# A change to a kernel

A Trainium2 kernel in Tile. Each change is traced through the code before it is run; then its result is given, and at the end why.

## The inputs

From the reference program:

~~~python
D_MODEL = 1024
BATCH = 1
SEQ = 2048
DEPTH = 1
DEC_BATCH = 8
DEC_SEQ = 1
PAST_LEN = 1024
PAGE_SIZE = 128
HEAD_DIM = 128
HEADS_PER_GROUP = 4
GROUPS = ((128, 1), (512, 4), (2048, 16))
N_GROUPS = len(GROUPS)
N_HEADS = N_GROUPS * HEADS_PER_GROUP
ATTN_QKV = N_HEADS * HEAD_DIM
ATTN_OUT = HEADS_PER_GROUP * HEAD_DIM
CONV_CH = D_MODEL // 2
CONV_WIDTH = 31
ALPHA = (2.0 * DEPTH) ** 0.25
BETA = (8.0 * DEPTH) ** -0.25
LN_EPS = 1e-5
NEG = -1e30
IN_SIZES = (ATTN_QKV, ATTN_QKV, ATTN_QKV, ATTN_OUT, 2 * CONV_CH, CONV_CH, D_MODEL, D_MODEL)
IN_COLS = sum(IN_SIZES)
SPLIT_POINTS = tuple(int(s) for s in np.cumsum(IN_SIZES)[:-1])
kernel_name = "hybrid_dilated_swa_conformer_conv_decode_step"
_first_inputs = setup_inputs
_narrow_inputs = setup_inputs
~~~

The reference program's inputs, by name, type and shape:

~~~text
x_prompt: float32 [1, 2048, 1024]
x_sample: float32 [8, 1, 1024]
c_prompt: float32 [1, 1024]
c_sample: float32 [8, 1024]
cache_kv_w128: float32 [8, 128, 2, 4, 128]
cache_kv_w512: float32 [8, 512, 2, 4, 128]
cache_kv_w2048: float32 [8, 1024, 2, 4, 128]
state_conv: float32 [8, 30, 512]
w_c: float32 [1024, 3072]
b_c: float32 [3072]
w_in: float32 [1024, 8704]
b_in: float32 [8704]
conv_w: float32 [31, 512]
conv_b: float32 [512]
conv_norm_g: float32 [512]
conv_norm_b: float32 [512]
w_pa: float32 [512, 1024]
w_pb: float32 [512, 1024]
w_o: float32 [1024, 1024]
ln_g: float32 [1024]
ln_b: float32 [1024]
~~~

## The kernel

This version passes the check below. Parts that the changes do not touch are left out, as marked.

~~~python
import math
from contextlib import ExitStack
import concourse.bass as bass
import concourse.tile as tile
from concourse import mybir
from concourse._compat import with_exitstack
F32 = mybir.dt.float32
F32R = mybir.dt.float32r
AF = mybir.ActivationFunctionType
OP = mybir.AluOpType
AX = mybir.AxisListType
PSUM = bass.MemoryType.PSUM
DRAM = bass.MemoryType.DRAM
P = 128
D = 1024
L = 2048
NB = 8
T = L + NB
KT = D // P
GROUPS = ((128, 1), (512, 4), (2048, 16))
NKEY = (128, 128, 64)
ALPHA = 2.0 ** 0.25
EPS = 1e-5
QSC = 128.0 ** -0.5
BIG = 1e30
UNITS = ((0, 0, 512), (1, 0, 512), (2, 0, 512), (3, 0, 256), (3, 256, 264))
C_Q, C_K, C_V, C_GA, C_UA, C_UG, C_GB, C_MA, C_MB = 0, 12, 24, 36, 40, 44, 48, 52, 60
K_ID, K_TB, K_SB, K_OH, K_END = 0, 128, 384, 707, 771
def slope(g, j):
    return 2.0 ** (-8.0 * (4 * g + j + 1) / 12.0)
def f32(ap):
    return ap.bitcast(F32)
@with_exitstack
def hybrid_layer(ctx: ExitStack, tc: tile.TileContext, I, O):
    nc = tc.nc
    ctx.enter_context(tc.manual_schedule())
    PE, ACT, DVE, POOL = nc.tensor, nc.scalar, nc.vector, nc.gpsimd
    def ld(out, in_):
        nc.sync.dma_start(out, in_)
    clock = {"pe": 0.0, "dve": 0.0}
    def cost(ap, per=1.17, fix=60):
        n = 1
        for s in ap.shape[1:]:
            n *= s
        clock["dve"] += (fix + per * n) / 1000.0
    def vts(out, a, s1, s2, op0, op1=None):
        cost(out, 0.8)
        if op1 is None:
            DVE.tensor_scalar(out, a, s1, None, op0=op0)
        else:
            DVE.tensor_scalar(out, a, s1, s2, op0=op0, op1=op1)
    def vtt(out, a, b, op):
        cost(out)
        DVE.tensor_tensor(out, a, b, op=op)
    def vstt(out, a, s, b, op0, op1):
        cost(out)
        DVE.scalar_tensor_tensor(out, a, s, b, op0=op0, op1=op1)
    def vred(out, a, op, negate=False):
        cost(a)
        DVE.tensor_reduce(out, a, axis=AX.X, op=op, negate=negate)
    def vcopy(out, a):
        cost(out, 1.0)
        DVE.tensor_copy(out, a)
    post = []
    def later(fn):
        post.append(fn)
    def flush():
        fns, post[:] = post[:], []
        for fn in fns:
            fn()
    cst = ctx.enter_context(tc.tile_pool(name="cst", bufs=1))
    hp = ctx.enter_context(tc.tile_pool(name="hp", bufs=1))
    dp = ctx.enter_context(tc.tile_pool(name="dp", bufs=1, space=DRAM))
    wa = ctx.enter_context(tc.tile_pool(name="wa", bufs=2))
    psA_cm = tc.tile_pool(name="psA", bufs=1, space=PSUM)
    psA = psA_cm.__enter__()
    def ps(tag, shape=(P, 512)):
        bufs = {"pm": 3, "S": 2, "PT": 2, "U": 1}[tag]
        return psA.tile(list(shape), F32, name="ps_" + tag, tag=tag, bufs=bufs)
    kc = cst.tile([P, K_SB], F32, name="kc")
    ld(kc, I["consts"][:, :K_SB])
    ident = kc[:, K_ID:K_ID + P]
    tab = kc[:, K_TB:K_TB + 256]
    mhalf = cst.tile([P, 1], F32, name="mhalf")
    DVE.memset(mhalf, -0.5)
    orow = [dp.tile([L, 3, 130], F32, name=f"orow{j}") for j in range(4)]
    og_d = dp.tile([4, P, T], F32, name="og_d")
    cg_d = dp.tile([4, P, T], F32, name="cg_d")
    tm_d = dp.tile([8, P, T], F32, name="tm_d")
    tn_d = dp.tile([8, P, T], F32, name="tn_d")
    smp_d = dp.tile([3, 3, 32, P], F32, name="smp_d")
    gate_d = dp.tile([9, D], F32, name="gate_d")
    def h_tiles(x):
        return [hp.tile([P, KT, 512 if c < 3 else 520], F32R, name=f"h{c}{x}", tag=f"h{c}{x}") for c in range(4)]
    raws, wts = {}, {}
    def w_load(col):
        r = wa.tile([P, 1056], F32, name="raw", tag="raw")[:, :D].rearrange("p (k n) -> p k n", n=P)
        ld(r, I["w_in"][:, col * P:(col + 1) * P].rearrange("(k p) n -> p k n", p=P))
        raws[col] = r
    def w_split(col):
        r = raws.pop(col)
        wH = wa.tile([P, KT, P], F32R, name="wH", tag="wH")
        wL = wa.tile([P, 1056], F32R, name="wL", tag="wL")[:, :D].rearrange("p (k n) -> p k n", n=P)
        ACT.activation(wH, r, AF.Copy)
        POOL.tensor_tensor(wL, r, f32(wH), op=OP.subtract)
        wts[col] = (wH, wL)
    seq = [("ma", 0, 0)]
# ... lines 108 to 119 left out
    n_mid = len(seq)
    seq += [("gb", 2, 0), ("gb", 3, 0)]
    def col_of(t):
        kind, a, b = t
        if kind in "qkv":
            return {"q": C_Q, "k": C_K, "v": C_V}[kind] + 4 * a + b
        return {"ga": C_GA, "ua": C_UA, "ug": C_UG, "gb": C_GB, "ma": C_MA, "mb": C_MB}[kind] + a
    st_cm = tc.tile_pool(name="st", bufs=1, side="right")
    st = st_cm.__enter__()
    ctok = st.tile([9, D], F32, name="ctok", tag="ctok")
    nc.scalar.dma_start(ctok[0:1, :], I["c_prompt"])
    nc.scalar.dma_start(ctok[1:9, :], I["c_sample"])
    def big(name):
        return st.tile([P, D], F32, name=name, tag="big", bufs=12)
    order = [(h, k) for h in range(2) for k in range(KT)]
    wcs, xs = {}, {}
    def wc_load(half, kt):
        wcs[half, kt] = big("wc")
        ld(wcs[half, kt], I["w_c"][kt * P:(kt + 1) * P, half * D:(half + 1) * D])
    def x_load(tt):
        xs[tt] = big("xs")
        ld(xs[tt], I["x_prompt"][0, tt * P:(tt + 1) * P, :])
    for hk in order[:12]:
        wc_load(*hk)
    bnat = st.tile([92, P], F32, name="bnat")
    nc.scalar.dma_start(bnat[0:68, :], I["b_in"].rearrange("(n p) -> n p", p=P))
    nc.scalar.dma_start(bnat[68:92, :], I["b_c"].rearrange("(n p) -> n p", p=P))
    cwn = st.tile([34, 512], F32, name="cwn")
    nc.scalar.dma_start(cwn[0:31, :], I["conv_w"])
    for r, nm in enumerate(("conv_b", "conv_norm_g", "conv_norm_b")):
        nc.scalar.dma_start(cwn[31 + r:32 + r, :], I[nm].rearrange("(o n) -> o n", o=1))
    cT = cst.tile([P, KT, 9], F32, name="cT")
    cHL = st.tile([P, KT, 18], F32R, name="cHL")
    pc = ps("PT", (P, KT, 9))
    for kt in range(KT):
# ... lines 155 to 158 left out
    bT = cst.tile([P, 92], F32, name="bT")
# ... lines 160 to 162 left out
    hbT = cst.tile([P, 68], F32, name="hbT")
    DVE.tensor_scalar(hbT, bT[:, 0:68], 0.5, None, op0=OP.mult)
    qbT = cst.tile([P, 12], F32, name="qbT")
    DVE.tensor_scalar(qbT, bT[:, 0:12], QSC, None, op0=OP.mult)
    cwT = cst.tile([P, 4, 34], F32, name="cwT")
    pw = ps("U", (P, 4, 34))
    for i in range(4):
        PE.transpose(pw[:, i, :], cwn[:, i * P:(i + 1) * P], ident[:34, :34])
    DVE.tensor_copy(cwT, pw)
    cgb = cst.tile([P, 4, 2], F32, name="cgb")
    DVE.tensor_scalar(cgb, cwT[:, :, 32:34], 0.5, None, op0=OP.mult)
    cgb4 = cst.tile([P, 4, 2], F32, name="cgb4")
    DVE.tensor_scalar(cgb4, cwT[:, :, 32:34], 0.25, None, op0=OP.mult)
    wcH = hp.tile([P, 4, D], F32R, name="wcH", tag="h3H")
    wcL = hp.tile([P, 4, D], F32R, name="wcL", tag="h3L")
    modT = [cst.tile([P, KT, 9], F32, name=f"modT{h}") for h in range(2)]
    for h in range(2):
        pmod = [ps("S", (18, 512)) for _ in range(2)]
        for kt in range(KT):
            i = h * KT + kt
            w = wcs.pop((h, kt))
            H, Lo = wcH[:, i % 4, :], wcL[:, i % 4, :]
            ACT.activation(H, w, AF.Copy)
            (POOL if i % 3 == 2 else DVE).tensor_tensor(Lo, w, f32(H), op=OP.subtract)
            if i + 12 < len(order):
                wc_load(*order[i + 12])
            if i == 4:
                w_load(col_of(seq[0]))
                for tt in range(4):
                    x_load(tt)
            for n in range(2):
                ns = slice(n * 512, (n + 1) * 512)
                PE.matmul(pmod[n], cHL[:, kt, :], H[:, ns], start=kt == 0, stop=False, skip_group_check=True)
                PE.matmul(pmod[n][0:9], cHL[:, kt, 0:9], Lo[:, ns], start=False, stop=kt == KT - 1, skip_group_check=True)
        mrow = st.tile([18, D], F32, name="mrow", tag="ctok")
        DVE.tensor_copy(mrow[:, 0:512], pmod[0])
        ACT.activation(mrow[:, 512:D], pmod[1], AF.Copy)
        pt = ps("PT", (P, KT, 18))
        for kt in range(KT):
            PE.transpose(pt[:, kt, :], mrow[:, kt * P:(kt + 1) * P], ident[:18, :18])
        bias = bT[:, 68 + KT * h:68 + KT * (h + 1)][:, :, None].to_broadcast([P, KT, 9])
        DVE.scalar_tensor_tensor(modT[h], pt[:, :, 0:9], float(h), bias, op0=OP.add, op1=OP.add)
        DVE.tensor_tensor(modT[h], modT[h], pt[:, :, 9:18], op=OP.add)
    shT, s1T = modT
    for tt in range(4, 12):
        x_load(tt)
    w_split(col_of(seq[0]))
    w_load(col_of(seq[1]))
    hH, hL = h_tiles("H"), h_tiles("L")
    def h_step(c, kt):
        px = ps(("S", "PT")[kt % 2])
        for i in range(4):
            PE.transpose(px[:, i * P:(i + 1) * P], xs[4 * c + i][:, kt * P:(kt + 1) * P], ident)
        H, Lo = hH[c][:, kt, 0:512], hL[c][:, kt, 0:512]
        tmp = st.tile([P, 512], F32, name="htmp", tag="htmp", bufs=3)
        DVE.tensor_scalar(tmp, px, s1T[:, kt, 0:1], shT[:, kt, 0:1], op0=OP.mult, op1=OP.add)
        ACT.activation(H, tmp, AF.Copy)
        (POOL if kt % 2 else DVE).tensor_tensor(Lo, tmp, f32(H), op=OP.subtract)
        if kt == KT - 1:
            for i in range(4):
                xs.pop(4 * c + i)
    def h_samples():
        xsm = st.tile([9, D], F32, name="xsm", tag="ctok")[:NB]
        ld(xsm, I["x_sample"].rearrange("b s d -> b (s d)"))
        px = ps("U", (P, KT, NB))
        for kt in range(KT):
            PE.transpose(px[:, kt, :], xsm[:, kt * P:(kt + 1) * P], ident[:NB, :NB])
        tmp = st.tile([P, KT, NB], F32, name="hs")
        DVE.tensor_tensor(tmp, px, s1T[:, :, 1:9], op=OP.mult)
        DVE.tensor_tensor(tmp, tmp, shT[:, :, 1:9], op=OP.add)
        ACT.activation(hH[3][:, :, 512:520], tmp, AF.Copy)
        DVE.tensor_tensor(hL[3][:, :, 512:520], tmp, f32(hH[3][:, :, 512:520]), op=OP.subtract)
    sqkv = {n: cst.tile([P, 3, 32], F32, name="s" + n) for n in "qkv"}
    sga = cst.tile([P, 4, NB], F32, name="sga")
    us = cst.tile([P, 4, NB], F32, name="us")
    oT = cst.tile([P, 4, NB], F32, name="oT")
    def products(p, col, c, n0, n, kt):
        wH, wL = wts[col]
        for x, (a, b) in enumerate(((wH, hH), (wH, hL), (wL, hH))):
            PE.matmul(p[:, :n], a[:, kt, :], b[c][:, kt, n0:n0 + n], start=kt == 0 and x == 0, stop=kt == KT - 1 and x == 2)
    pend = []
    def settle():
        fns, pend[:] = pend[:], []
        for fn in fns:
            fn()
    def unit(col, c, n0, n, ev, late=False):
        p = ps("pm")
        for kt in range(KT):
            products(p, col, c, n0, n, kt)
        clock["pe"] += 24 * n / 2400.0
        settle()
        if late:
            pend.append(lambda: ev(p, c, n0, n))
        else:
            ev(p, c, n0, n)
    def permuted(dst, g, c, n0, n):
        if g == 0:
            return dst[:, c * 512 + n0:c * 512 + n0 + n]
        if g == 1:
            v = dst.rearrange("p (r c i) -> p r c i", r=4, c=4)
            return v[:, :, c, n0 // 4:(n0 + n) // 4].rearrange("p r i -> p i r")
        v = dst.rearrange("p (r i) -> p r i", r=16)
        t0 = c * 512 + n0
        return v[:, :, t0 // 16:(t0 + n) // 16].rearrange("p r i -> p i r")
    def ev_qkv(kind, g, j, dst):
        idx = 4 * g + j
        col = {"q": C_Q, "k": C_K, "v": C_V}[kind] + idx
        bias = qbT[:, idx:idx + 1] if kind == "q" else bT[:, col:col + 1]
        sc = QSC if kind == "q" else 1.0
        def ev(p, c, n0, n):
            npr = min(n, 512 * (c + 1) - 512 * c - n0)
            src = p[:, :npr]
            if g:
                src = src.rearrange("p (i r) -> p i r", r=4 if g == 1 else 16)
            ACT.activation(permuted(dst, g, c, n0, npr), src, AF.Identity, bias=bias, scale=sc)
            if n > npr:
                ACT.activation(sqkv[kind].rearrange("p g (b j) -> p g b j", j=4)[:, g, :, j], p[:, npr:n], AF.Identity,
                               bias=bias, scale=sc)
        return ev
    def ev_merge(dst_d, d, col, pool, tag="ev", bufs=2):
        def ev(p, c, n0, n):
            e = pool.tile([P, 512], F32, name="ev", tag=tag, bufs=bufs)
            ACT.activation(e[:, :n], p[:, :n], AF.Tanh, bias=hbT[:, col:col + 1], scale=0.5)
            later(lambda: ld(dst_d[d, :, c * 512 + n0:c * 512 + n0 + n], e[:, :n]))
        return ev
    def ev_ga(j, pool, otp):
        col = C_GA + j
        def ev(p, c, n0, n):
            npr = min(n, 512 - n0)
            th = pool.tile([P, 512], F32, name="th", tag="th", bufs=1)
            ACT.activation(th[:, :n], p[:, :n], AF.Tanh, bias=hbT[:, col:col + 1], scale=0.5)
            e = pool.tile([P, 512], F32, name="ev", tag="ev", bufs=2)
            ACT.activation(e[:, :n], p[:, :n], AF.Identity, bias=bT[:, col:col + 1])
            if n > npr:
                vstt(sga[:, j, :], th[:, npr:n], 1.0, e[:, npr:n], OP.add, OP.mult)
            po = otp(c, n0, npr)
            vtt(e[:, :npr], e[:, :npr], po, OP.mult)
            vstt(e[:, :npr], th[:, :npr], 1.0, e[:, :npr], OP.add, OP.mult)
            later(lambda: ld(og_d[j, :, c * 512 + n0:c * 512 + n0 + npr], e[:, :npr]))
        return ev
    def batches(g):
        if g == 0:
            return [[(n, n > 0) for n in range(2 * b, 2 * b + 2)] for b in range(8)]
        if g == 1:
            out = [[(4 * r, False) for r in range(4)]]
            for c in range(1, 4):
                for r in (0, 2):
                    out.append([(4 * r + c, True), (4 * (r + 1) + c, True)])
            return out
        return [[(r, False) for r in range(4 * b, 4 * b + 4)] for b in range(4)]
    def orow_ap(g, j, blks):
        b0, nb = blks[0][0], len(blks)
        if g == 0:
            return orow[j][:].rearrange("(n q) g x -> q n g x", q=P)[:, b0:b0 + nb, g, :]
        if g == 1:
            v = orow[j][:].rearrange("(c q r) g x -> c q r g x", c=4, r=4)
            r0, c0 = b0 // 4, b0 % 4
            return v[c0, :, r0:r0 + nb, g, :]
        return orow[j][:].rearrange("(q r) g x -> q r g x", r=16)[:, b0:b0 + nb, g, :]
    def attention(g, j, hi, Q, K, V):
# ... lines 323 to 325 left out
        def segs(blks):
            o, s = [], 0
            for b, prev in blks:
                o.append((b, prev, s))
                s += 2 if prev else 1
            return o
        def s_qk(i):
            S = ps("S", (P, 4, P))
# ... lines 334 to 338 left out
            X = ra.tile([P, 4, P], F32, name="X", tag="X", bufs=2)
            mz = ra.tile([P, 4, 2], F32, name="mz", tag="mz", bufs=4)
# ... lines 341 to 356 left out
        def s_tr(i):
            X, mz = stt[i]
            ns = sum(2 if p else 1 for _, p in bts[i])
            pt = ps("PT", (P, 4, P))
            for s in range(ns):
                PE.transpose(pt[:, s, :], X[:, s, :], ident)
            clock["pe"] += 0.11 * ns
            Y = ra.tile([P, 4, P], F32, name="Y", tag="Y", bufs=2)
            ACT.activation(Y[:, :ns, :], pt[:, :ns, :], AF.Copy)
            stt[i][0] = Y
        def s_pv(i):
            Y, mz = stt.pop(i)
            nb = len(bts[i])
            U = ps("U", (P, 4, P))
# ... lines 371 to 376 left out
            Uo = ra.tile([P, 4, 130], F32, name="Uo", tag="Uo", bufs=2)
# ... lines 378 to 391 left out
    def kv_out(which, g, j, r0, nr):
        if g == 0:
            return O["kv_w128_prompt"][0, :, which, j, :][:, None, :]
        if g == 1:
            return O["kv_w512_prompt"][0, :, which, j, :].rearrange("(i r) d -> i r d", r=4)[:, r0:r0 + nr, :]
        return O["kv_w2048_prompt"][0, :, which, j, :].rearrange("(i r) d -> i r d", r=16)[:, r0:r0 + nr, :]
    def k_rows(g, j, K):
        grp = {0: [[15]], 1: [[3, 7, 11, 15]], 2: [list(range(4 * i, 4 * i + 4)) for i in range(4)]}[g]
        for i, bl in enumerate(grp):
            pt = ps("PT", (P, 4, P))
            for s, b in enumerate(bl):
                PE.transpose(pt[:, s, :], K[:, b * P:(b + 1) * P], ident)
            Y = ra.tile([P, 4, P], F32, name="Y", tag="Y", bufs=2)
            nb = len(bl)
            vcopy(Y[:, :nb, :], pt[:, :nb, :])
            later(lambda Y=Y, i=i, nb=nb: ld(kv_out(0, g, j, 4 * i if g == 2 else 0, nb), Y[:, :nb, :]))
            yield
    def v_rows(g, j, vT, V):
        for i in range(4):
            pt = ps("PT", (P, 4, P))
            for s in range(4):
                PE.transpose(pt[:, s, :], vT[:, (4 * i + s) * P:(4 * i + s + 1) * P], ident)
            vcopy(V[:, 4 * i:4 * i + 4, :], pt)
            if i % 2:
                if i == 3:
                    bl = {0: slice(15, 16), 1: slice(3, 16, 4), 2: slice(0, 16)}[g]
                    later(lambda: ld(kv_out(1, g, j, 0, {0: 1, 1: 4, 2: 16}[g]), V[:, bl, :]))
                yield
    def combiner(j, bufs, pool):
        ov = orow[j][:].rearrange("(n q) g x -> q n (g x)", q=P)
        part = {}
        def load(c):
            o = bufs[c % 2].rearrange("p (n g x) -> p n g x", n=4, g=3)
            ld(o.rearrange("p n g x -> p n (g x)"), ov[:, 4 * c:4 * c + 4, :])
            part[c] = o
        def work(c):
            o = part[c]
            sm = pool.tile([P, 32], F32, name="cs", tag="cs", bufs=2)
            M, R = sm[:, 0:4], sm[:, 4:8]
            F = sm[:, 8:20].rearrange("p (n g) -> p n g", g=3)
            Z = sm[:, 20:32].rearrange("p (n g) -> p n g", g=3)
# ... lines 433 to 445 left out
        def out(c, n0, npr):
            po = ps("S")
            for i in range(npr // P):
                PE.transpose(po[:, i * P:(i + 1) * P], part[c][:, n0 // P + i, 0, 0:P], ident)
            clock["pe"] += 0.44
            return po[:, :npr]
        return load, work, out
    lane = []
    done = set()
    def mark(gen, *names):
        yield from gen
        done.update(names)
    def step_lane():
        while lane:
            try:
                next(lane[0])
                return True
            except StopIteration:
                lane.pop(0)
        return False
    def guard(name):
        while name not in done:
            flush()
            assert step_lane() or name in done, name
    conv_lane = []
    def ga_tile(i, j, bufs, pool, ticks):
        load, work, out = combiner(j, bufs, pool)
        ev = ev_ga(j, pool, out)
        load(0)
        load(1)
        for k, (c, n0, n) in enumerate(UNITS):
# ... lines 477 to 486 left out
    def conv_step():
        while conv_lane:
            try:
                next(conv_lane[0])
                return True
            except StopIteration:
                conv_lane.pop(0)
        if ("conv", 3) in done and "tail" not in done:
            done.add("tail")
            lane.append(mark(conv_samples(), "csamp"))
            lane.append(conv_norm())
        return False
    def tick():
        flush()
        step_lane()
        if "csamp" in done:
            step_lane()
        clock["dve"] = max(clock["dve"], clock["pe"] - 8)
        while clock["dve"] < clock["pe"]:
            if not conv_step():
                break
    def prefetch(i, k):
        if k == 1 and i + 1 < len(seq):
            w_split(col_of(seq[i + 1]))
            if i + 2 < len(seq):
                w_load(col_of(seq[i + 2]))
    col = col_of(seq[0])
    ev = ev_merge(tm_d, 0, col, st, "htmp", 3)
    steps = [(c, kt) for c in range(4) for kt in range(KT)]
    AHEAD = 3
    for s in range(len(steps) + AHEAD):
        if s < len(steps):
            h_step(*steps[s])
            if s == KT - 1:
                for tt in range(12, 16):
                    x_load(tt)
            if s == 2 * KT:
                h_samples()
        if s >= AHEAD:
            c, kt = steps[s - AHEAD]
            parts = [(n0, n) for cc, n0, n in UNITS if cc == c]
            if kt == 0:
                pcur = [ps("pm") for _ in parts]
            for p, (n0, n) in zip(pcur, parts):
                products(p, col, c, n0, n, kt)
            if kt == KT - 1:
                flush()
                for p, (n0, n) in zip(pcur, parts):
                    ev(p, c, n0, n)
                prefetch(0, c)
    flush()
    st_cm.__exit__(None, None, None)
    ra_cm = tc.tile_pool(name="ra", bufs=2, side="right")
    ra = ra_cm.__enter__()
    hd = {n: ra.tile([P, L], F32, name="hd_" + n, tag="hd_" + n, bufs=1) for n in ("k0", "k1", "q", "v")}
    Vn = ra.tile([P, 16, P], F32, name="hd_V", tag="hd_V", bufs=1)
    for i in range(1, n_attn):
        kind, a, b = seq[i]
        col = col_of(seq[i])
# ... lines 546 to 568 left out
        for k, (c, n0, n) in enumerate(UNITS):
# ... lines 570 to 584 left out
    r4 = ctx.enter_context(tc.tile_pool(name="r4", bufs=1, side="right"))
    rb_cm = tc.tile_pool(name="rb", bufs=1, side="right")
    rb = rb_cm.__enter__()
    stg = rb.tile([P, 2 * D], F32, name="stg")
    ys = {}
    def ytile(i, dt=F32):
        return r4.tile([P, 2112], dt, name=f"y{i}", tag=f"y{i}")
    def evt(tag="ev", bufs=2):
        return r4.tile([P, 528], F32, name=tag, tag=tag, bufs=bufs)
    def rows_bcast(ap, n):
        return ap.rearrange("(o n) -> o n", o=1).to_broadcast([n, ap.shape[0]])
    def s_attn():
        y2, y3 = ytile(2), ytile(3)
        nat = [y2[:32, 384 * n:384 * (n + 1)].rearrange("p (g d) -> p g d", g=3) for n in range(3)]
        SC = y2[:, 1152:1248].rearrange("p (g r) -> p g r", g=3)
        PT = y2[:, 1248:1344].rearrange("p (g r) -> p g r", g=3)
        Sr = y2[:32, 1344:1667]
        SB = y2[:32, 1667:1990]
        ms = y2[:32, 1990:1998]
        OH = y2[:, 2000:2064].rearrange("p (b m) -> p b m", b=NB)
        ld(SB, I["consts"][:32, K_SB:K_SB + 323])
        ld(OH.rearrange("p b m -> p (b m)"), I["consts"][:, K_OH:K_OH + 64])
        for n, nm in enumerate("qkv"):
            pt = ps("PT", (32, 3, P))
# ... lines 609 to 614 left out
        for g, nm in enumerate(("kv_w128_sample", "kv_w512_sample", "kv_w2048_sample")):
# ... lines 616 to 619 left out
        def rows(g, w, b0, nb):
            v = caches[g][b0:b0 + nb, 0:NKEY[g] * GROUPS[g][1]:GROUPS[g][1], w, :, :]
            return v.rearrange("b r j d -> r b (j d)")
        def k_load(i):
            g, bp = work[i]
            h = i % 2
            kk = y3[:NKEY[g], h * D:(h + 1) * D]
            ld(kk.rearrange("p (b x) -> p b x", b=2), rows(g, 0, 2 * bp, 2))
            qq = stg[:NKEY[g], h * D:(h + 1) * D]
            ld(qq, rows_bcast(smp_d[0, g, 8 * bp:8 * bp + 8, :].rearrange("r d -> (r d)"), NKEY[g]))
            return kk, qq
# ... lines 631 to 639 left out
        def v_load(b):
            t = (y3, stg)[b % 2][:, 0:1536].rearrange("p (g x) -> p g x", g=3)
            for g in range(3):
                ld(t[:NKEY[g], g:g + 1, :], rows(g, 1, b, 1))
            return t
        vt = [v_load(0)]
        pS = ps("PT", (32, 320))
# ... lines 647 to 653 left out
        ACT.activation(Sr, Sr, AF.Exp, bias=ms[:, 0:1], accum_out=ms[:, 1:2])
# ... lines 655 to 658 left out
        pt = ps("PT", (P, 96))
# ... lines 660 to 689 left out
        pt = ps("PT", (P, 64))
# ... lines 691 to 695 left out
        pg = [ps("S", (9, 512)) for _ in range(2)]
        bcg, gr = y3[:9, 0:D], y3[:9, D:2 * D]
        ld(bcg, rows_bcast(I["b_c"][2 * D:3 * D], 9))
        def g_load(kt):
            t = stg[:, (kt % 2) * D:(kt % 2 + 1) * D]
            ld(t, I["w_c"][kt * P:(kt + 1) * P, 2 * D:3 * D])
            return t
        nxt = [g_load(0), g_load(1)]
        yield
        for kt in range(KT):
# ... lines 706 to 717 left out
    def u_rows(i, u):
        pt = ps("PT", (30, 256))
        PE.transpose(pt[:, 0:P], u[:, L:L + 30], ident)
        PE.transpose(pt[:NB, P:2 * P], us[:, i, :], ident)
        e = stg[:30, 256 * i:256 * (i + 1)]
        vcopy(e[:, 0:P], pt[:, 0:P])
        vcopy(e[:NB, P:2 * P], pt[:NB, P:2 * P])
        later(lambda: ld(O["conv_prompt"][0, :, i * P:(i + 1) * P], e[:, 0:P]))
        later(lambda: ld(O["conv_sample"][:, 29, i * P:(i + 1) * P], e[:NB, P:2 * P]))
        yield
    def conv(i, u):
        if i >= 2:
            guard("samples")
        y = ys[i] = ytile(i)
        cw = cwT[:, i, :]
        vts(y[:, :L], u[:, 0:L], cw[:, 0:1], cw[:, 31:32], OP.mult, OP.add)
        yield
        for t in range(1, 31):
            vstt(y[:, :L], u[:, t:t + L], cw[:, t:t + 1], y[:, :L], OP.mult, OP.add)
            yield
        done.add(("conv", i))
# ... lines 739 to 744 left out
            pt = ps("PT", (P, 240))
# ... lines 746 to 755 left out
    def rstd_of(sm, m):
        POOL.tensor_scalar(sm[:m, 2:3], sm[:m, 1:2], EPS, None, op0=OP.add)
        POOL.tensor_tensor(sm[:m, 2:3], sm[:m, 2:3], mhalf[:m], op=OP.pow)
        vstt(sm[:m, 3:4], sm[:m, 0:1], -1.0, sm[:m, 2:3], OP.mult, OP.mult)
    def conv_norm():
        nrm = rb.tile([P, 2080], F32, name="nrm", tag="u", bufs=2)[:, :2048].rearrange("p (t n) -> p t n", t=4)
        for c in range(5):
            tt = [(c * 512 + P * k, P) for k in range(4)] if c < 4 else [(L, NB)]
            nt, n = (4, 512) if c < 4 else (1, NB)
            for k, (t0, m) in enumerate(tt):
                px = ps("S")
                for i in range(4):
                    PE.transpose(px[:m, i * P:(i + 1) * P], ys[i][:, t0:t0 + m], ident)
                sm = r4.tile([P, 4], F32, name="lnm", tag="lnm", bufs=4)
                st6 = r4.tile([P, 6], F32, name="ln6", tag="ln6", bufs=2)
# ... lines 771 to 781 left out
                pt = ps("PT")
# ... lines 783 to 793 left out
    def ev_glu(kind, i, col, u):
        def ev(p, c, n0, n):
            npr = min(n, 512 - n0)
            uv = u[:, 30 + c * 512 + n0:30 + c * 512 + n0 + npr]
            if kind == "ua":
                ACT.activation(uv, p[:, :npr], AF.Identity, bias=hbT[:, col:col + 1], scale=0.5)
                if n > npr:
                    ACT.activation(us[:, i, :], p[:, npr:n], AF.Identity, bias=hbT[:, col:col + 1], scale=0.5)
                return
            th = evt()
            ACT.activation(th[:, :n], p[:, :n], AF.Tanh, bias=hbT[:, col:col + 1], scale=0.5)
            vstt(uv, th[:, :npr], 1.0, uv, OP.add, OP.mult)
            if n > npr:
                vstt(us[:, i, :], th[:, npr:n], 1.0, us[:, i, :], OP.add, OP.mult)
        return ev
    def ev_gb(i, col):
        def ev(p, c, n0, n):
            th = evt("th", 1)
            t0 = c * 512 + n0
            ACT.activation(th[:, :n], p[:, :n], AF.Tanh, bias=hbT[:, col:col + 1], scale=0.5)
            e = evt()
            vstt(e[:, :n], p[:, :n], bT[:, col:col + 1], ys[i][:, t0:t0 + n], OP.add, OP.mult)
            vstt(e[:, :n], th[:, :n], 1.0, e[:, :n], OP.add, OP.mult)
            later(lambda: ld(cg_d[i, :, t0:t0 + n], e[:, :n]))
        return ev
    lane.append(mark(s_attn(), "samples"))
    utile = {}
    for i in range(n_attn, n_mid):
        kind, a, _ = seq[i]
        col = col_of(seq[i])
        if kind == "ua":
# ... lines 825 to 828 left out
            u = utile[a] = rb.tile([P, 2080], F32, name="u", tag="u", bufs=2)
# ... lines 830 to 833 left out
        elif kind in ("ma", "mb"):
            ev = ev_merge(tm_d if kind == "ma" else tn_d, a, col, r4)
        elif kind == "ga":
# ... lines 837 to 839 left out
            ub = rb.tile([P, 2080], F32, name="cmb", tag="u", bufs=2)
# ... lines 841 to 844 left out
        for k, (c, n0, n) in enumerate(UNITS):
# ... lines 846 to 866 left out
    rc = ctx.enter_context(tc.tile_pool(name="rc", bufs=1, side="right"))
    oH, oL, bH, bL = (rc.tile([P, 4, 264], F32R, name=n) for n in ("oH", "oL", "bH", "bL"))
    gs = rc.tile([NB, D], F32, name="gs")
    wC = {}
    pieces = []
    for nm, k0, tag in (("w_pa", 0, 0), ("w_pb", 0, 1), ("w_o", 0, 2), ("w_o", 4, 3)):
        for k in range(4):
            pieces.append((nm, k0 + k, tag, k))
    praw = {}
    def p_load(x):
        nm, kt, tag, k = pieces[x]
        r = wa.tile([P, 1056], F32, name="raw", tag="raw")[:, :D]
        ld(r, I[nm][kt * P:(kt + 1) * P, :])
        praw[x] = r
    def p_split(x):
        nm, kt, tag, k = pieces[x]
        if k == 0:
            wC[tag] = (hp.tile([P, 4, D], F32R, name=f"wc{tag}H", tag=f"h{tag}H"),
                       hp.tile([P, 4, D], F32R, name=f"wc{tag}L", tag=f"h{tag}L"))
        H, Lo = (t[:, k, :] for t in wC[tag])
        r = praw.pop(x)
        ACT.activation(H, r, AF.Copy)
        (DVE if k % 2 else POOL).tensor_tensor(Lo, r, f32(H), op=OP.subtract)
        if x + 2 < len(pieces):
            p_load(x + 2)
    def oc_load(cc):
        t0, n = 256 * cc, 256 if cc < 7 else 264
        for src, H, Lo, eng in ((og_d, oH, oL, DVE), (cg_d, bH, bL, POOL)):
            r = rc.tile([P, 4, 264], F32, name="ocr", tag="ocr")
            ld(r[:, :, :n], src[:].rearrange("j p t -> p j t")[:, :, t0:t0 + n])
            ACT.activation(H[:, :, :n], r[:, :, :n], AF.Copy)
            eng.tensor_tensor(Lo[:, :, :n], r[:, :, :n], f32(H[:, :, :n]), op=OP.subtract)
    pair = [("gb", 2), ("gb", 3)]
    w_split(col_of(seq[n_mid + 1]))
    evs = [ev_gb(a, C_GB + a) for _, a in pair]
    p_load(0)
    p_load(1)
    x_next = 0
    for k, (c, n0, n) in enumerate(UNITS):
        for z in range(2):
            unit(C_GB + 2 + z, c, n0, n, evs[z])
            flush()
            u = 2 * k + z
            lim = {1: 2, 2: 4, 3: 6, 4: 8, 5: 10, 6: 12, 9: 14}.get(u, 0)
            while x_next < lim:
                p_split(x_next)
                x_next += 1
            if u == 5:
                oc_load(0)
    flush()
    psA_cm.__exit__(None, None, None)
    psC = ctx.enter_context(tc.tile_pool(name="psC", bufs=4, space=PSUM))
    yH, yL = ytile(0, F32R), ytile(1, F32R)
    yH, yL = (t.rearrange("p (d n) -> p d n", d=8) for t in (yH, yL))
    yc2, yc3 = ytile(2), ytile(3)
    gate, lng, lnb = yc2[:, 0:D], yc2[:, D:2 * D], yc3[:, 0:D]
    def m_load(cc, h):
        t0, n = 256 * cc, 256 if cc < 7 else 264
        out = []
        for src in (tm_d, tn_d):
            t = wa.tile([P, 1056], F32, name="mrg", tag=("wL", "raw")[h]).rearrange("p (d n) -> p d n", d=4)
            ld(t[:, :, :n], src[4 * h:4 * h + 4, :, t0:t0 + n].rearrange("d p t -> p d t"))
            out.append(t)
        return out
    xbuf = [wa.tile([P, D], F32, name="xr", tag="wH") for _ in range(2)] + [yc3[:, D:2 * D]]
    toks = [(t * P, P) for t in range(16)] + [(L, NB)]
    xt = {}
    def xr_load(t):
        t0, m = toks[t]
        b = xbuf[t % 3][:m]
        ld(b, I["x_prompt"][0, t0:t0 + m, :] if m == P else I["x_sample"].rearrange("b s d -> b (s d)"))
        xt[t] = b
    mg = m_load(0, 0)
    def epilogue(t, py):
        t0, m = toks[t]
        x = xt.pop(t)
        gt = gate if m == P else gs
        st = r4.tile([P, 2, 6], F32, name="st", tag="st", bufs=2)
        sm = r4.tile([P, 4], F32, name="lnm", tag="lnm", bufs=4)
        for h in range(2):
            hs = slice(h * 512, (h + 1) * 512)
            tmp = evt("th", 1)
            vtt(tmp[:m, :512], py[h][:m], gt[:m, hs], OP.mult)
            vstt(x[:, hs], x[:, hs], ALPHA, tmp[:m, :512], OP.mult, OP.add)
            DVE.bn_stats(st[:m, h, :], x[:, hs])
        DVE.bn_aggr(sm[:m, 0:2], st[:m])
        rstd_of(sm, m)
        ACT.activation(x, x, AF.Identity, bias=sm[:m, 3:4], scale=sm[:m, 2:3])
        POOL.tensor_tensor(x, x, lng[:m], op=OP.mult)
        POOL.tensor_tensor(x, x, lnb[:m], op=OP.add)
        dst = O["y_prompt"][0, t0:t0 + m, :] if m == P else O["y_sample"].rearrange("b s d -> b (s d)")
        def store():
            ld(dst, x)
            if t + 3 < len(toks):
                xr_load(t + 3)
        later(store)
    for cc in range(8):
        n = 256 if cc < 7 else 264
        mgn = []
        for d in range(8):
            pp = [psC.tile([P, 512], F32, name="pab", tag="pab") for _ in range(2)]
# ... lines 968 to 974 left out
            e1, e2 = evt(), pp[1]
            tm, tn = mg[2 * (d // 4)][:, d % 4, :n], mg[2 * (d // 4) + 1][:, d % 4, :n]
            vstt(e1[:, :n], tm, 1.0, pp[0][:, :n], OP.add, OP.mult)
            vstt(e2[:, :n], tn, 1.0, pp[1][:, :n], OP.add, OP.mult)
            vtt(e1[:, :n], e1[:, :n], e2[:, :n], OP.add)
            ACT.activation(yH[:, d, :n], e1[:, :n], AF.Copy)
            vtt(yL[:, d, :n], e1[:, :n], f32(yH[:, d, :n]), OP.subtract)
            if cc == 0 and d < 2:
                p_split(14 + d)
                if d:
                    mg += m_load(0, 1)
                    for t in range(3):
                        xr_load(t)
                    ld(gate, rows_bcast(gate_d[0], P))
                    ld(lng, rows_bcast(I["ln_g"], P))
                    ld(lnb, rows_bcast(I["ln_b"], P))
                    ld(gs, gate_d[1:9, :])
            if d == 3:
                flush()
            if cc < 7 and d in (4, 7):
                mgn += m_load(cc + 1, d // 5)
        mg = mgn
        if cc < 7:
            oc_load(cc + 1)
        for t in [2 * cc, 2 * cc + 1] + ([16] if cc == 7 else []):
            c0 = toks[t][0] - 256 * cc
            m = toks[t][1]
            py = [psC.tile([P, 512], F32, name="py", tag="py") for _ in range(2)]
            for d in range(8):
                wH, wL = (w[:, d % 4, :] for w in wC[2 + d // 4])
                first, last = d == 0, d == 7
                for a, w, f, l in ((yH, wH, first, False), (yH, wL, False, False), (yL, wH, False, last)):
# ... lines 1007 to 1010 left out
_INS = ["x_prompt", "x_sample", "c_prompt", "c_sample", "cache_kv_w128", "cache_kv_w512", "cache_kv_w2048", "state_conv",
        "w_c", "b_c", "w_in", "b_in", "conv_w", "conv_b", "conv_norm_g", "conv_norm_b", "w_pa", "w_pb", "w_o", "ln_g",
        "ln_b"]
_OUTS = [("y_prompt", (1, L, D)), ("y_sample", (NB, 1, D)), ("kv_w128_prompt", (1, 128, 2, 4, 128)),
# ... lines 1015 to 1032 left out
def kernel(**inputs):
# ... lines 1034 to 1039 left out
    I = {n: nc.dram_tensor(n, a.shape, mybir.dt.from_np(a.dtype), kind="ExternalInput").ap() for n, a in arrays.items()}
    O = {n: nc.dram_tensor(n, s, F32, kind="ExternalOutput").ap() for n, s in _OUTS}
# ... lines 1042 to 1046 left out
~~~

## The check

Each version is built for the chip and then run in the instruction-level simulator with its race detector on. The run must end, and the outputs must be finite and agree with the reference within bounds. A version can fail by a data race, a semaphore race, a deadlock, NaN or inf, wrong values, a read of memory that it has not written, or a refusal by the build. The simulator fills memory that was never written with NaN and refuses most reads of bytes that still belong to an earlier tile. Tile gives a tile its slot at its first write; tiles of one tag take their slots in the order in which the code first writes them, while other ready work may be reordered; a deadlock over slots is found when the kernel is built. The race detector takes semaphore waits and drains, with what follows from them, as order. Queue order serves between TensorE's matmuls and transposes, except in the row-tile case below; on another engine it does not order a compute instruction's write after an earlier compute instruction's read, whatever the distance. It also counts as data races, when nothing orders them, two engines on one PSUM bank and 32-partition quadrant, reads included; two matmuls from different row tiles of one tiling mode into one bank and quadrant; and two Pool instructions in which different Q7 cores both read or both write the same 16 partitions, the cores being counted from each operand's start partition. A wait on an engine's compute instruction covers its earlier compute instructions. Most reads of SBUF or PSUM bytes last written under another tensor's name are refused, padding included.

## Change 1, to the kernel above

~~~diff
--- before.py
+++ after.py
@@ -90,8 +90,8 @@
     tn_d = dp.tile([8, P, T], F32, name="tn_d")
     smp_d = dp.tile([3, 3, 32, P], F32, name="smp_d")
     gate_d = dp.tile([9, D], F32, name="gate_d")
-    def h_tiles(x):
-        return [hp.tile([P, KT, 512 if c < 3 else 520], F32R, name=f"h{c}{x}", tag=f"h{c}{x}") for c in range(4)]
+    def h_tiles(x, n, c0=0):
+        return [hp.tile([P, KT, 512 if c < 3 else 520], F32R, name=f"h{c}{x}", tag=f"h{c}{x}") for c in range(c0, c0 + n)]
     raws, wts = {}, {}
     def w_load(col):
         r = wa.tile([P, 1056], F32, name="raw", tag="raw")[:, :D].rearrange("p (k n) -> p k n", n=P)
@@ -129,17 +129,19 @@
     ctok = st.tile([9, D], F32, name="ctok", tag="ctok")
     nc.scalar.dma_start(ctok[0:1, :], I["c_prompt"])
     nc.scalar.dma_start(ctok[1:9, :], I["c_sample"])
-    def big(name):
-        return st.tile([P, D], F32, name=name, tag="big", bufs=12)
-    order = [(h, k) for h in range(2) for k in range(KT)]
+    order = [(b, h, k) for b in range(4) for h in range(2) for k in range(2)]
     wcs, xs = {}, {}
-    def wc_load(half, kt):
-        wcs[half, kt] = big("wc")
-        ld(wcs[half, kt], I["w_c"][kt * P:(kt + 1) * P, half * D:(half + 1) * D])
+    def wc_load(b, h, k):
+        wcs[b, h, k] = st.tile([P, 4, 256], F32, name="wc", tag="wc", bufs=4)
+        ld(wcs[b, h, k], I["w_c"][k * 512:(k + 1) * 512, h * D + b * 256:h * D + (b + 1) * 256].rearrange("(k p) n -> p k n", p=P))
     def x_load(tt):
-        xs[tt] = big("xs")
+        xs[tt] = st.tile([P, D], F32, name="xs", tag="xs", bufs=8)
         ld(xs[tt], I["x_prompt"][0, tt * P:(tt + 1) * P, :])
-    for hk in order[:12]:
+    for hk in order[:2]:
+        wc_load(*hk)
+    for tt in range(4):
+        x_load(tt)
+    for hk in order[2:4]:
         wc_load(*hk)
     bnat = st.tile([92, P], F32, name="bnat")
     nc.scalar.dma_start(bnat[0:68, :], I["b_in"].rearrange("(n p) -> n p", p=P))
@@ -173,51 +175,50 @@
     DVE.tensor_scalar(cgb, cwT[:, :, 32:34], 0.5, None, op0=OP.mult)
     cgb4 = cst.tile([P, 4, 2], F32, name="cgb4")
     DVE.tensor_scalar(cgb4, cwT[:, :, 32:34], 0.25, None, op0=OP.mult)
-    wcH = hp.tile([P, 4, D], F32R, name="wcH", tag="h3H")
-    wcL = hp.tile([P, 4, D], F32R, name="wcL", tag="h3L")
-    modT = [cst.tile([P, KT, 9], F32, name=f"modT{h}") for h in range(2)]
-    for h in range(2):
-        pmod = [ps("S", (18, 512)) for _ in range(2)]
-        for kt in range(KT):
-            i = h * KT + kt
-            w = wcs.pop((h, kt))
-            H, Lo = wcH[:, i % 4, :], wcL[:, i % 4, :]
+    wcH = hp.tile([P, 4, 4, 256], F32R, name="wcH", tag="h3H")
+    wcL = hp.tile([P, 4, 4, 256], F32R, name="wcL", tag="h3L")
+    modT = cst.tile([P, 2, KT, 9], F32, name="modT")
+    mbias = cst.tile([P, 2, KT], F32, name="mbias")
+    DVE.tensor_copy(mbias[:, 0, :], bT[:, 68:68 + KT])
+    DVE.tensor_scalar(mbias[:, 1, :], bT[:, 68 + KT:68 + 2 * KT], 1.0, None, op0=OP.add)
+    shT, s1T = modT[:, 0], modT[:, 1]
+    def mod_products(b, h, pmod):
+        for k in range(2):
+            i = 4 * b + 2 * h + k
+            w = wcs.pop((b, h, k))
+            H, Lo = wcH[:, i % 4], wcL[:, i % 4]
             ACT.activation(H, w, AF.Copy)
             (POOL if i % 3 == 2 else DVE).tensor_tensor(Lo, w, f32(H), op=OP.subtract)
-            if i + 12 < len(order):
-                wc_load(*order[i + 12])
-            if i == 4:
-                w_load(col_of(seq[0]))
-                for tt in range(4):
-                    x_load(tt)
-            for n in range(2):
-                ns = slice(n * 512, (n + 1) * 512)
-                PE.matmul(pmod[n], cHL[:, kt, :], H[:, ns], start=kt == 0, stop=False, skip_group_check=True)
-                PE.matmul(pmod[n][0:9], cHL[:, kt, 0:9], Lo[:, ns], start=False, stop=kt == KT - 1, skip_group_check=True)
-        mrow = st.tile([18, D], F32, name="mrow", tag="ctok")
-        DVE.tensor_copy(mrow[:, 0:512], pmod[0])
-        ACT.activation(mrow[:, 512:D], pmod[1], AF.Copy)
-        pt = ps("PT", (P, KT, 18))
-        for kt in range(KT):
-            PE.transpose(pt[:, kt, :], mrow[:, kt * P:(kt + 1) * P], ident[:18, :18])
-        bias = bT[:, 68 + KT * h:68 + KT * (h + 1)][:, :, None].to_broadcast([P, KT, 9])
-        DVE.scalar_tensor_tensor(modT[h], pt[:, :, 0:9], float(h), bias, op0=OP.add, op1=OP.add)
-        DVE.tensor_tensor(modT[h], modT[h], pt[:, :, 9:18], op=OP.add)
-    shT, s1T = modT
-    for tt in range(4, 12):
-        x_load(tt)
-    w_split(col_of(seq[0]))
-    w_load(col_of(seq[1]))
-    hH, hL = h_tiles("H"), h_tiles("L")
+            if i + 4 < len(order):
+                wc_load(*order[i + 4])
+            o = pmod[:, h * 256:(h + 1) * 256]
+            for x in range(4):
+                kt = 4 * k + x
+                PE.matmul(o, cHL[:, kt, :], H[:, x, :], start=kt == 0, stop=False, skip_group_check=True)
+                PE.matmul(o[0:9], cHL[:, kt, 0:9], Lo[:, x, :], start=False, stop=kt == KT - 1, skip_group_check=True)
+    def mod_finish(b, pmod):
+        mrow = st.tile([18, 512], F32, name="mrow", tag="ctok")
+        DVE.tensor_copy(mrow, pmod)
+        pt = ps("PT", (P, 2, 2, 18))
+        for x in range(4):
+            PE.transpose(pt[:, x // 2, x % 2, :], mrow[:, x * P:(x + 1) * P], ident[:18, :18])
+        m = modT[:, :, 2 * b:2 * b + 2, :]
+        DVE.tensor_tensor(m, pt[:, :, :, 0:9], mbias[:, :, 2 * b:2 * b + 2][:, :, :, None].to_broadcast([P, 2, 2, 9]), op=OP.add)
+        DVE.tensor_tensor(m, m, pt[:, :, :, 9:18], op=OP.add)
+    hH, hL = h_tiles("H", 3), h_tiles("L", 3)
+    h_low = []
     def h_step(c, kt):
         px = ps(("S", "PT")[kt % 2])
         for i in range(4):
             PE.transpose(px[:, i * P:(i + 1) * P], xs[4 * c + i][:, kt * P:(kt + 1) * P], ident)
         H, Lo = hH[c][:, kt, 0:512], hL[c][:, kt, 0:512]
-        tmp = st.tile([P, 512], F32, name="htmp", tag="htmp", bufs=3)
+        tmp = st.tile([P, 512], F32, name="htmp", tag="htmp", bufs=4)
         DVE.tensor_scalar(tmp, px, s1T[:, kt, 0:1], shT[:, kt, 0:1], op0=OP.mult, op1=OP.add)
         ACT.activation(H, tmp, AF.Copy)
-        (POOL if kt % 2 else DVE).tensor_tensor(Lo, tmp, f32(H), op=OP.subtract)
+        if h_low:
+            h_low.pop()()
+        eng = DVE if (8 * c + kt) % 3 == 2 else POOL
+        h_low.append(lambda: eng.tensor_tensor(Lo, tmp, f32(H), op=OP.subtract))
         if kt == KT - 1:
             for i in range(4):
                 xs.pop(4 * c + i)
@@ -249,6 +250,8 @@
         p = ps("pm")
         for kt in range(KT):
             products(p, col, c, n0, n, kt)
+            if kt == 3 and n > 300 and "csamp" in done:
+                step_lane()
         clock["pe"] += 24 * n / 2400.0
         settle()
         if late:
@@ -499,8 +502,6 @@
     def tick():
         flush()
         step_lane()
-        if "csamp" in done:
-            step_lane()
         clock["dve"] = max(clock["dve"], clock["pe"] - 8)
         while clock["dve"] < clock["pe"]:
             if not conv_step():
@@ -511,29 +512,54 @@
             if i + 2 < len(seq):
                 w_load(col_of(seq[i + 2]))
     col = col_of(seq[0])
-    ev = ev_merge(tm_d, 0, col, st, "htmp", 3)
+    ev = ev_merge(tm_d, 0, col, st, "htmp", 4)
     steps = [(c, kt) for c in range(4) for kt in range(KT)]
-    AHEAD = 3
-    for s in range(len(steps) + AHEAD):
-        if s < len(steps):
-            h_step(*steps[s])
-            if s == KT - 1:
-                for tt in range(12, 16):
-                    x_load(tt)
-            if s == 2 * KT:
-                h_samples()
-        if s >= AHEAD:
-            c, kt = steps[s - AHEAD]
-            parts = [(n0, n) for cc, n0, n in UNITS if cc == c]
-            if kt == 0:
-                pcur = [ps("pm") for _ in parts]
+    pcur = []
+    def first_products(s):
+        c, kt = steps[s]
+        parts = [(n0, n) for cc, n0, n in UNITS if cc == c]
+        if kt == 0:
+            pcur[:] = [ps("pm") for _ in parts]
+        for p, (n0, n) in zip(pcur, parts):
+            products(p, col, c, n0, n, kt)
+        if kt == KT - 1:
+            flush()
             for p, (n0, n) in zip(pcur, parts):
-                products(p, col, c, n0, n, kt)
-            if kt == KT - 1:
-                flush()
-                for p, (n0, n) in zip(pcur, parts):
-                    ev(p, c, n0, n)
-                prefetch(0, c)
+                ev(p, c, n0, n)
+            prefetch(0, c)
+    w_load(col)
+    at = 0
+    for b in range(4):
+        pmod = ps("S", (18, 512))
+        mod_products(b, 0, pmod)
+        while at < 2 * b:
+            first_products(at)
+            at += 1
+        mod_products(b, 1, pmod)
+        mod_finish(b, pmod)
+        if b == 0:
+            w_split(col)
+            w_load(col_of(seq[1]))
+            for tt in range(4, 8):
+                x_load(tt)
+        h_step(0, 2 * b)
+        h_step(0, 2 * b + 1)
+    for tt in range(8, 12):
+        x_load(tt)
+    hH += h_tiles("H", 1, 3)
+    hL += h_tiles("L", 1, 3)
+    for s in range(KT, len(steps)):
+        h_step(*steps[s])
+        if s == 2 * KT:
+            h_samples()
+            for tt in range(12, 16):
+                x_load(tt)
+        first_products(at)
+        at += 1
+    h_low.pop()()
+    while at < len(steps):
+        first_products(at)
+        at += 1
     flush()
     st_cm.__exit__(None, None, None)
     ra_cm = tc.tile_pool(name="ra", bufs=2, side="right")
@@ -872,47 +898,58 @@
     for nm, k0, tag in (("w_pa", 0, 0), ("w_pb", 0, 1), ("w_o", 0, 2), ("w_o", 4, 3)):
         for k in range(4):
             pieces.append((nm, k0 + k, tag, k))
-    praw = {}
+    wst = [ytile(0), ytile(1)]
+    praw = [wa.tile([P, 1056], F32, name="raw", tag="raw")[:, :D] for _ in range(2)]
+    praw += [wst[(x // 2) % 2][:, (x % 2) * D:(x % 2 + 1) * D] for x in range(14)]
     def p_load(x):
         nm, kt, tag, k = pieces[x]
-        r = wa.tile([P, 1056], F32, name="raw", tag="raw")[:, :D]
-        ld(r, I[nm][kt * P:(kt + 1) * P, :])
-        praw[x] = r
+        ld(praw[x], I[nm][kt * P:(kt + 1) * P, :])
     def p_split(x):
         nm, kt, tag, k = pieces[x]
         if k == 0:
             wC[tag] = (hp.tile([P, 4, D], F32R, name=f"wc{tag}H", tag=f"h{tag}H"),
                        hp.tile([P, 4, D], F32R, name=f"wc{tag}L", tag=f"h{tag}L"))
         H, Lo = (t[:, k, :] for t in wC[tag])
-        r = praw.pop(x)
-        ACT.activation(H, r, AF.Copy)
-        (DVE if k % 2 else POOL).tensor_tensor(Lo, r, f32(H), op=OP.subtract)
-        if x + 2 < len(pieces):
-            p_load(x + 2)
-    def oc_load(cc):
+        ACT.activation(H, praw[x], AF.Copy)
+        (DVE if k % 2 else POOL).tensor_tensor(Lo, praw[x], f32(H), op=OP.subtract)
+        if x >= 2 and x + 4 < len(pieces):
+            p_load(x + 4)
+    ocr = {}
+    def oc_load(cc, z):
         t0, n = 256 * cc, 256 if cc < 7 else 264
-        for src, H, Lo, eng in ((og_d, oH, oL, DVE), (cg_d, bH, bL, POOL)):
-            r = rc.tile([P, 4, 264], F32, name="ocr", tag="ocr")
-            ld(r[:, :, :n], src[:].rearrange("j p t -> p j t")[:, :, t0:t0 + n])
-            ACT.activation(H[:, :, :n], r[:, :, :n], AF.Copy)
-            eng.tensor_tensor(Lo[:, :, :n], r[:, :, :n], f32(H[:, :, :n]), op=OP.subtract)
-    pair = [("gb", 2), ("gb", 3)]
+        r = ocr[z] = rc.tile([P, 4, 264], F32, name="ocr", tag="ocr")
+        ld(r[:, :, :n], (og_d, cg_d)[z][:].rearrange("j p t -> p j t")[:, :, t0:t0 + n])
+    def oc_split(cc, z):
+        n = 256 if cc < 7 else 264
+        (H, Lo), r = ((oH, oL), (bH, bL))[z], ocr.pop(z)
+        ACT.activation(H[:, :, :n], r[:, :, :n], AF.Copy)
+        (DVE, POOL)[z].tensor_tensor(Lo[:, :, :n], r[:, :, :n], f32(H[:, :, :n]), op=OP.subtract)
+    def m_load(cc, h):
+        t0, n = 256 * cc, 256 if cc < 7 else 264
+        out = []
+        for src in (tm_d, tn_d):
+            t = wa.tile([P, 1056], F32, name="mrg", tag=("raw", "wL")[h]).rearrange("p (d n) -> p d n", d=4)
+            ld(t[:, :, :n], src[4 * h:4 * h + 4, :, t0:t0 + n].rearrange("d p t -> p d t"))
+            out.append(t)
+        return out
     w_split(col_of(seq[n_mid + 1]))
-    evs = [ev_gb(a, C_GB + a) for _, a in pair]
-    p_load(0)
-    p_load(1)
-    x_next = 0
-    for k, (c, n0, n) in enumerate(UNITS):
-        for z in range(2):
-            unit(C_GB + 2 + z, c, n0, n, evs[z])
-            flush()
-            u = 2 * k + z
-            lim = {1: 2, 2: 4, 3: 6, 4: 8, 5: 10, 6: 12, 9: 14}.get(u, 0)
-            while x_next < lim:
-                p_split(x_next)
-                x_next += 1
-            if u == 5:
-                oc_load(0)
+    evs = [ev_gb(a, C_GB + a) for a in (2, 3)]
+    for x in range(6):
+        p_load(x)
+    todo = {1: ["oc_load(0, 0)"], 2: [0, 1], 3: [2, 3, "oc_split(0, 0)", "oc_load(0, 1)"], 4: [4, 5], 5: [6, 7, "m_load"],
+            6: [8, 9, "oc_split(0, 1)"], 7: [10], 8: [11], 9: [12]}
+    mg = []
+    for u in range(2 * len(UNITS)):
+        c, n0, n = UNITS[u // 2]
+        unit(C_GB + 2 + u % 2, c, n0, n, evs[u % 2])
+        flush()
+        for x in todo.get(u, ()):
+            if x == "m_load":
+                mg = m_load(0, 0)
+            elif isinstance(x, int):
+                p_split(x)
+            else:
+                (oc_load if "load" in x else oc_split)(0, int(x[-2]))
     flush()
     psA_cm.__exit__(None, None, None)
     psC = ctx.enter_context(tc.tile_pool(name="psC", bufs=4, space=PSUM))
@@ -920,14 +957,6 @@
     yH, yL = (t.rearrange("p (d n) -> p d n", d=8) for t in (yH, yL))
     yc2, yc3 = ytile(2), ytile(3)
     gate, lng, lnb = yc2[:, 0:D], yc2[:, D:2 * D], yc3[:, 0:D]
-    def m_load(cc, h):
-        t0, n = 256 * cc, 256 if cc < 7 else 264
-        out = []
-        for src in (tm_d, tn_d):
-            t = wa.tile([P, 1056], F32, name="mrg", tag=("wL", "raw")[h]).rearrange("p (d n) -> p d n", d=4)
-            ld(t[:, :, :n], src[4 * h:4 * h + 4, :, t0:t0 + n].rearrange("d p t -> p d t"))
-            out.append(t)
-        return out
     xbuf = [wa.tile([P, D], F32, name="xr", tag="wH") for _ in range(2)] + [yc3[:, D:2 * D]]
     toks = [(t * P, P) for t in range(16)] + [(L, NB)]
     xt = {}
@@ -936,7 +965,6 @@
         b = xbuf[t % 3][:m]
         ld(b, I["x_prompt"][0, t0:t0 + m, :] if m == P else I["x_sample"].rearrange("b s d -> b (s d)"))
         xt[t] = b
-    mg = m_load(0, 0)
     def epilogue(t, py):
         t0, m = toks[t]
         x = xt.pop(t)
@@ -952,8 +980,11 @@
         DVE.bn_aggr(sm[:m, 0:2], st[:m])
         rstd_of(sm, m)
         ACT.activation(x, x, AF.Identity, bias=sm[:m, 3:4], scale=sm[:m, 2:3])
-        POOL.tensor_tensor(x, x, lng[:m], op=OP.mult)
-        POOL.tensor_tensor(x, x, lnb[:m], op=OP.add)
+        for h in range(2) if t >= 15 else (None,):
+            hs = slice(0, D) if h is None else slice(h * 512, (h + 1) * 512)
+            eng = DVE if h == 0 else POOL
+            eng.tensor_tensor(x[:, hs], x[:, hs], lng[:m, hs], op=OP.mult)
+            eng.tensor_tensor(x[:, hs], x[:, hs], lnb[:m, hs], op=OP.add)
         dst = O["y_prompt"][0, t0:t0 + m, :] if m == P else O["y_sample"].rearrange("b s d -> b (s d)")
         def store():
             ld(dst, x)
@@ -979,9 +1010,9 @@
             vtt(e1[:, :n], e1[:, :n], e2[:, :n], OP.add)
             ACT.activation(yH[:, d, :n], e1[:, :n], AF.Copy)
             vtt(yL[:, d, :n], e1[:, :n], f32(yH[:, d, :n]), OP.subtract)
-            if cc == 0 and d < 2:
-                p_split(14 + d)
-                if d:
+            if cc == 0 and d < 3:
+                p_split(13 + d)
+                if d == 0:
                     mg += m_load(0, 1)
                     for t in range(3):
                         xr_load(t)
@@ -995,8 +1026,10 @@
                 mgn += m_load(cc + 1, d // 5)
         mg = mgn
         if cc < 7:
-            oc_load(cc + 1)
-        for t in [2 * cc, 2 * cc + 1] + ([16] if cc == 7 else []):
+            for z in range(2):
+                oc_load(cc + 1, z)
+                oc_split(cc + 1, z)
+        for t in [2 * cc, 2 * cc + 1] if cc < 7 else [16, 14, 15]:
             c0 = toks[t][0] - 256 * cc
             m = toks[t][1]
             py = [psC.tile([P, 512], F32, name="py", tag="py") for _ in range(2)]
~~~

### Trace

1. Hunks, in order.
   - `h_tiles` takes a count and a first index; tags h0..h3 H/L are unchanged.
   - `big` (12 slots) becomes `wc` (4) and `xs` (8). `w_c` is loaded in [P,4,256] blocks ordered (b,h,k).
   - The modulation becomes `mod_products`/`mod_finish` over four b, with one `S` bank per b and the new `mbias` and `modT`.
   - `h_step` defers its low-part subtract through `h_low`; `htmp` goes to 4 buffers.
   - A `step_lane()` moves from `tick` into `unit`.
   - The first column is re-pipelined with `first_products` and `at`.
   - The tail's weight staging moves to `wst = [ytile(0), ytile(1)]`; `oc_load` is split from `oc_split`; `m_load` moves up and its tags swap.
   - The epilogue halves its Pool work at t >= 15; `p_split` 13..15 runs in the cc = 0 loop; the last tokens are reordered.

2. Space. `wc` takes 4 x 4096 and `xs` 8 x 4096 bytes, together 49152, the same as 12 x 4096. `htmp` adds 2048 and `mbias` 64. `mrow` shrinks inside tag `ctok`. Growth is small; no sum is made here.

3. `w_c` indexing. `w_c[k*512:(k+1)*512, h*D+b*256:...]` rearranged to [128,4,256] gives kt = 4k+x, which `mod_products` uses. The load index is i = 4b+2h+k and `wc_load(*order[i+4])` follows the reads of i. With 4 slots, trip 0 reloads slot 0, and trip 11 loads the last block, 15. `wcH[:, i%4]` is rewritten at i+4, after PE's reads of i in code order. This closes.

4. Does the second half's `start=kt == 0` damage the first half in the same bank? The Trainium skill's PSUM page says that `first_mm` clears bits over the whole bank and quadrant, but not data. The h = 0 group has run kt 0..7 before h = 1 starts, so nothing more accumulates there. The first half's data stays readable. This closes.

5. `mod_finish`. Transpose x goes to `pt[:, x//2, x%2, :]`, so h = x//2 and the kt offset is x%2, matching `modT[:, :, 2*b:2*b+2, :]`. `mbias` row 1 has the +1 added. The add has one PSUM input and three free dims. Bytes of modT for kt 2b and 2b+1 are written before `h_step(0, 2*b)`. This closes.

6. `xs`. Tiles 0..3 and 4..7 fill 8 slots. Tiles 8..11 load after `h_step(0,7)`, the last read of 0..3. Tiles 12..15 load at s = 16, after `h_step(1,7)`. This closes.

7. Deferred low parts: is each `hL` slice written before PE reads it?
   - `h_step(0,0)` finds `h_low` empty and appends low0. `h_step(0,1)` runs `h_low.pop()()`, which is low0, and appends low1.
   - At b = 1, `while at < 2 * b` calls `first_products(0)` and `first_products(1)`.
   - The second issues a matmul on `hL[0][:, 1, 0:512]`. Low1 is issued only inside `h_step(0,2)`, at the end of b = 1.
   - So the matmul precedes the only write of that slice in the code. Nothing earlier writes that slice of tag h0L. At b = 2 and b = 3 the same holds for kt 3 and kt 5.
   - From s = 8 on, at = s - 2, and those slices are written in time.
   - This is a fault: a read of never-written bytes, on every order that keeps the traced read before the traced write. It shows only in simulation.

8. Tail staging, loads. `praw[2..15]` cycle through wst[0] halves 0 and 1, then wst[1] halves 0 and 1. First loads are 0..5; `p_split(x)` for x = 2..11 loads x+4 into the half just read. Load 6 goes where 2 was and 15 where 11 was. The halves agree.

9. Tail staging, lifetime. For piece 13, (13-2)//2 = 5, odd, so it lies in wst[1], tag y1. For pieces 14 and 15 the quotient is 6, even, so they lie in wst[0], tag y0. `todo` ends with `9: [12]`, so 13, 14 and 15 are split in the cc = 0 loop, at d = 0, 1, 2.
   - Before that loop, `yH, yL = ytile(0, F32R), ytile(1, F32R)` makes new tiles of the same tags. Pool r4 has bufs=1 and `ytile` gives no other count, so each tag has one slot.
   - At d = 0 the code writes `ACT.activation(yH[:, d, :n], ...)`, the new y0 tile's first write, then `yL`, and only afterwards `p_split(13)`.
   - `p_split(14)`, with `ACT.activation(H, praw[x], AF.Copy)` reading wst[0], comes at d = 1, and `p_split(15)` at d = 2.

10. Can the yH write get its slot? A tile is released when all its accessors are done. wst[0]'s accessors include the two later ACT copies and the POOL and DVE subtracts. The first yH write needs that release, while the ACT copies of pieces 14 and 15 stand behind it on ACT's strict FIFO. yL on DVE likewise needs wst[1], whose last reader is `p_split(13)`, placed after it: its ACT copy sits behind the stalled yH write, and its subtract, k = 1 on DVE, behind the yL write. That is a cycle over slots.

11. Could reordering break the cycle? The `p_split` work does not depend on yH, so a free scheduler could bring it forward. However, the kernel enters `tc.manual_schedule()`, and its hand-placed pipelining (`later`, `flush`, the lanes) fits issue in the written order. On that order no instruction ahead of the yH write can free y0. The cycle stands, and slot cycles are found at the build.

12. Remaining places. `m_load(0,0)` takes the two raw slots at u = 5, after pieces 0 and 1 were split at u = 2. `oc_load(0,1)` comes after `oc_split(0,0)`, so the single `ocr` slot is free. The half-width DVE and Pool operations at t >= 15 touch disjoint column halves with legal SBUF operands. The lambda in `h_low` binds per-call locals. Lines inside `conv_samples` and `conv_norm` are left out, so the moved `step_lane` cannot be followed fully; the verdict does not rest on it.

13. Weighing. Two faults were found. The early read of `hL[0]` at kt = 1 would be a read of unwritten bytes once the program runs. The cycle between the first yH write and the remaining wst[0] reads would stop the build, so it is met first, provided the manual schedule holds the written order. The forecast is a deadlock over slot y0 (with y1), found at build time; failing that, the unwritten read.

Verdict before the run: it deadlocks (chance of passing: 3 in 100).

### Result

The version deadlocked.

~~~text
DeadlockException: Deadlock detected!
Tile y0_14208 (needed by I-14244, InstActivation from kernel.py::1011) is waiting for a slot of tag 'y0' (without tag= or offset=, a tile's tag is its name) of pool 'r4' (bufs=1); all of that tag's slots are held by y0_13824.
Tile pab_14327 (needed by I-14329, InstMatmult from kernel.py::1004) is waiting for a slot of tag 'pab' (without tag= or offset=, a tile's tag is its name) of pool 'psC' (bufs=4); all of that tag's slots are held by pab_14259, pab_14260, pab_14293, pab_14294.
Tile mrg_14391 (needed by I-14392, InstDMACopy from kernel.py::39) is waiting for a slot of tag 'raw' of pool 'wa' (bufs=2); all of that tag's slots are held by mrg_14056, mrg_14058.
If the tiles on a line above must be live at the same time, raise bufs= for their tag or give some of them another tag.
  line 1075, in kernel: with tile.TileContext(nc) as tc:
~~~

## Trying a fix

Steps 9 and 10 hold: y0_14208 is `yH`, I-14244 its first ACT write, y0_13824 `wst[0]`, still owed to pieces 14 and 15. The pab and mrg lines follow. Pieces 13 to 15 must be split before that write; step 7's early read is mended too.

~~~diff
--- before.py
+++ after.py
@@ -533,5 +533,5 @@
         pmod = ps("S", (18, 512))
         mod_products(b, 0, pmod)
-        while at < 2 * b:
+        while at < 2 * b - 1:
             first_products(at)
             at += 1
@@ -938,5 +938,5 @@
         p_load(x)
     todo = {1: ["oc_load(0, 0)"], 2: [0, 1], 3: [2, 3, "oc_split(0, 0)", "oc_load(0, 1)"], 4: [4, 5], 5: [6, 7, "m_load"],
-            6: [8, 9, "oc_split(0, 1)"], 7: [10], 8: [11], 9: [12]}
+            6: [8, 9, "oc_split(0, 1)"], 7: [10], 8: [11], 9: [12, 13, 14, 15]}
     mg = []
     for u in range(2 * len(UNITS)):
@@ -1011,6 +1011,5 @@
             ACT.activation(yH[:, d, :n], e1[:, :n], AF.Copy)
             vtt(yL[:, d, :n], e1[:, :n], f32(yH[:, d, :n]), OP.subtract)
-            if cc == 0 and d < 3:
-                p_split(13 + d)
+            if cc == 0:
                 if d == 0:
                     mg += m_load(0, 1)
~~~

All staged pieces are now read before `yH` and `yL` are first written, so y0 and y1 come free. Loads 13 to 15 are issued by the splits of 9 to 11, in time. In the first column the products trail by three steps, as `AHEAD = 3` had it, so each low part is written before its matmul. No tile is added. What remains is a hidden fault in left-out lines or from the moved `step_lane`. Chance of passing: 84 in 100.

The patched version passed the check.

The run confirms that both mends together pass the check; neither was tested alone, and the patched version was not run on a chip. "In the first column the products trail by three steps" holds only from s = 8 on: in the loop over b the last `first_products` call follows `h_step(0, 2*b - 1)` for kt 2b - 2, one step behind, which still puts it after its low part. The patch cures the fault but gives up splitting pieces 13 to 15 inside the cc = 0 loop. "Pieces 13 to 15 must be split before that write" is too strict: piece 13 lies in `wst[1]`, which the first `yL` write needs, and giving `yH` and `yL` other free tags could also serve.

## Why change 1 failed

The rule that decides it is the settled one on slots: with bufs=1, the first write of a new `y0` tile waits until every access to the old one is done.

The earlier kernel also had `yH, yL = ytile(0, F32R), ytile(1, F32R)`, but its late pieces lay in `wa` tag `raw`, so `y0` carried no pending reader.

Step 7's fault has another rule: a tile's bytes have to be written in the code before the matmul that reads them.

On a chip. The build stops while the instructions are being ordered, so no program exists and nothing reaches a chip.

The trace in hindsight. The forecast was right. Steps 9 and 10 decided it.

Step 11 rested on a guess, that the manual schedule keeps the written order on ACT. The message settles that doubt by naming `y0` and the waiting activation. It does not list a separate `y1` wait, so that half of step 10 stays inferred from the code; `yL` also reads the blocked `yH`.

The second fault, in step 7, recounts correctly, but no run showed it, since the build stopped first; the patched version mends it. That step's "It shows only in simulation" is wrong: any run in that order would multiply bytes of `hL[0]` that the subtract has not yet written.

To carry over. When staging data is moved into a tag that a later tile reuses, list every access to the old tile whose slot the later tile must take. Check that neither such an access nor anything it waits for stands behind the new tile's first write, on that write's engine or through another instruction that waits for it.
